# A change to a kernel

A Trainium2 kernel in Tile for eight cores. Each change is traced through the code before it is run; then its result is given, and at the end why.

## The inputs

From the reference program:

~~~python
D_MODEL = 1024
BATCH = 1
SEQ = 1024
DEPTH = 1
MIX_WIDTH = D_MODEL
ATTN_WIDTH = MIX_WIDTH // 2
CONV_WIDTH = MIX_WIDTH - ATTN_WIDTH
DIFF_HEAD_DIM = 64
V_HEAD_DIM = 2 * DIFF_HEAD_DIM
N_ATTN_HEADS = ATTN_WIDTH // V_HEAD_DIM
CONV_KERNEL = 31
FFN_HIDDEN = ((-(-8 * D_MODEL // 3) + 255) // 256) * 256
PLE_DIM = 256
Q_BLOCK = 128
IN_COLS = 3 * ATTN_WIDTH + 2 * CONV_WIDTH
EPS = 1e-6
kernel_name = "hybrid_diffattn_conformer_conv_block"
_drawn_inputs = setup_float32
def setup_float32(seed: int = 0) -> dict:
    key = jax.random.key(0)
    ks = jax.random.split(key, 24)
    f32 = jnp.float32
    def nrm(k, shape, scale):
        return jax.random.normal(k, shape, f32) * scale
    def gain(k, shape):
        return 1.0 + 0.05 * jax.random.normal(k, shape, f32)
    L = DEPTH
    return {
        "x": nrm(ks[0], (BATCH, SEQ, D_MODEL), 1.0),
        "p": nrm(ks[1], (DEPTH, BATCH, SEQ, PLE_DIM), 1.0),
        "attn_norm": gain(ks[2], (L, D_MODEL)),
        "w_in": nrm(ks[3], (L, D_MODEL, IN_COLS), D_MODEL ** -0.5),
        "q_norm": gain(ks[4], (L, DIFF_HEAD_DIM)),
        "k_norm": gain(ks[5], (L, DIFF_HEAD_DIM)),
        "lambda_q1": nrm(ks[6], (L, DIFF_HEAD_DIM), 0.1),
        "lambda_k1": nrm(ks[7], (L, DIFF_HEAD_DIM), 0.1),
        "lambda_q2": nrm(ks[8], (L, DIFF_HEAD_DIM), 0.1),
        "lambda_k2": nrm(ks[9], (L, DIFF_HEAD_DIM), 0.1),
        "head_norm": gain(ks[10], (L, V_HEAD_DIM)),
        "conv_w": nrm(ks[11], (L, CONV_KERNEL, CONV_WIDTH), CONV_KERNEL ** -0.5),
        "conv_b": nrm(ks[12], (L, CONV_WIDTH), 0.02),
        "conv_ln_g": gain(ks[13], (L, CONV_WIDTH)),
        "conv_ln_b": nrm(ks[14], (L, CONV_WIDTH), 0.02),
        "w_out": nrm(ks[15], (L, MIX_WIDTH, D_MODEL), MIX_WIDTH ** -0.5),
        "ffn_norm": gain(ks[16], (L, D_MODEL)),
        "w_gate": nrm(ks[17], (L, D_MODEL, FFN_HIDDEN), D_MODEL ** -0.5),
        "w_up": nrm(ks[18], (L, D_MODEL, FFN_HIDDEN), D_MODEL ** -0.5),
        "w_down": nrm(ks[19], (L, FFN_HIDDEN, D_MODEL), FFN_HIDDEN ** -0.5),
        "ple_norm": gain(ks[20], (L, D_MODEL)),
        "w_ple_gate": nrm(ks[21], (L, D_MODEL, D_MODEL), D_MODEL ** -0.5),
        "w_ple_proj": nrm(ks[22], (L, PLE_DIM, D_MODEL), PLE_DIM ** -0.5),
    }
def setup_float32(seed=0):
    import zlib
    import numpy as np
    out = dict(_drawn_inputs(seed))
    spreads = {}
    factors = {'lambda_q1': 184.04,
     'lambda_k2': 200.0,
     'conv_b': 4.334,
     'conv_ln_g': 2.72,
     'conv_ln_b': 7.948,
     'ple_norm': 26.15,
     'q_norm': 4.344,
     'k_norm': 3.82,
     'head_norm': 2.886,
     'lambda_k1': 8.0,
     'ffn_norm': 2.883}
    for name, (base, spread) in spreads.items():
        noise = np.random.default_rng([zlib.crc32(name.encode()), seed]).standard_normal(out[name].shape)
        drawn = base * np.exp(spread * noise) if base else spread * noise
        out[name] = __import__('jax').numpy.asarray(drawn.astype(out[name].dtype))
    for name, factor in factors.items():
        out[name] = (out[name] * factor).astype(out[name].dtype)
    return out
def setup_inputs():
    return {k: jnp.asarray(v).astype(jnp.bfloat16) for k, v in setup_float32(0).items()}
~~~

## The kernel

This version passes the check below. Parts that the changes do not touch are left out, as marked.

~~~python
import contextlib
import numpy as np
import ml_dtypes
from concourse import bass, mybir
from concourse.libnrt import (
    TRN2_NUM_CORES_PER_NODE,
    PhysicalAddress,
    get_dma_mask_from_physical,
    logical_to_physical_core_id,
)
NODE = TRN2_NUM_CORES_PER_NODE
BF = mybir.dt.bfloat16
F32 = mybir.dt.float32
F16 = mybir.dt.float16
AX = mybir.AxisListType.X
# ... lines 16 to 21 left out
EPS = 1e-6
G8 = [list(range(8))]
def input_shard_spec():
    return {}
def const_tables():
# ... lines 27 to 29 left out
    per = np.zeros((8, 128, 8), np.float32)
    for pid in range(8):
        h, half = pid // 2, pid % 2
        slope = 2.0 ** (-8.0 * (h + 1) / 4)
        per[pid, :, 0] = -slope
        per[pid, :, 1] = slope * (1.0 if half == 0 else -1.0)
        per[pid, :, 2] = -512.0 * slope
        per[pid, :, 3] = 1.0 if half == 0 else 0.0
        per[pid, :, 4] = 1.0 if half == 1 else 0.0
        per[pid, :, 5] = -0.5
    return b16.astype(ml_dtypes.bfloat16), eye.astype(np.float16), f32, per
def node_tables():
    return {par: [logical_to_physical_core_id(lg, par, trn_type="TRN2") for lg in range(NODE)] for par in (0, 1)}
def kernel(tc, ins, outs):
    nc = tc.nc
    T = node_tables()
# ... lines 46 to 51 left out
    per_d = nc.inline_tensor(per_np, name="per_c")
    def arms():
        for arm in tc.SwitchCoreId([POOL], n=n_arms):
            tab = T[arm.node_id_4 & 1]
            yield arm, tab, tab.index(arm.pa.phys)
    def send_to(cc, arm, dst_phys, o, i, sem):
        pa = PhysicalAddress.from_phys(dst_phys)
        cc.remote_dma(o, i, remote_sem=sem, pid=pa.pnc, routing_id=pa.rid,
                      dma_engine_mask=get_dma_mask_from_physical(arm.pa.phys, dst_phys))
    def send_partner(cc, o, i, sem):
        for arm, tab, me in arms():
            send_to(cc, arm, tab[me ^ 1], o, i, sem)
    def after(inst, dep):
        if dep is not None:
            tc.add_manual_dep(inst.ins, dep.ins.name, mybir.DependencyInfo(mybir.DependencyClass.Sync, mybir.DependencyReason.DATA), reason="pace")
    x = ins["x"]
    w_in = ins["w_in"]
    with contextlib.ExitStack() as st:
        cp = st.enter_context(tc.sbuf_pool(name="const", bufs=1))
        wp = st.enter_context(tc.sbuf_pool(name="wts", bufs=1))
        sp = st.enter_context(tc.sbuf_pool(name="work", bufs=1))
        sp2 = st.enter_context(tc.sbuf_pool(name="work2", bufs=2))
        ps = st.enter_context(tc.psum_pool(name="ps", bufs=2))
        psw = st.enter_context(tc.psum_pool(name="psw", bufs=1))
        pid = nc.sync.partition_id()
        pid_a = nc.scalar.partition_id()
        pid_p = nc.gpsimd.partition_id()
        hh_s, half_s = nc.sync.snap(pid // 2), nc.sync.snap(pid % 2)
        hh_a = nc.scalar.snap(pid_a // 2)
        hh_p = nc.gpsimd.snap(pid_p // 2)
        xall = sp.tile([128, 4, 1024], BF, name="xall", tag="e1")
        xt = [xall[:, t, :] for t in range(4)]
        wqkv = sp.tile([128, 8, 3, 128], BF, name="wqkv", tag="wqkv")
        wag = sp.tile([128, 2, 8, 128], BF, name="wag", tag="wag")
        def w_cols(hh, s):
            return w_in[0, :, bass.ds(hh * 128 + s * 512, 128)].rearrange("(kt p) c -> p kt c", p=128)
        lam4 = cp.tile([128, 4, 64], BF, name="lam4")
        for i, nm in enumerate(("lambda_q1", "lambda_k1", "lambda_q2", "lambda_k2")):
            nc.scalar.dma_start(out=lam4[:, i, :], in_=ins[nm][0:1, :].broadcast_to([128, 64]))
        for t in range(4):
# ... lines 92 to 97 stand in the diff
        nc.gpsimd.dma_start(out=gA[:], in_=ins["attn_norm"][0, :].rearrange("(t c) -> c t", c=128))
        b16 = cp.tile([128, 256], BF, name="b16")
        nc.gpsimd.dma_start(out=b16[:], in_=b16_d[:, :])
# ... lines 101 to 108 stand in the diff
            nc.sync.dma_start(out=vec[64 * m:64 * m + 64, 0:1], in_=ins["q_norm"][0:1, :].rearrange("o c -> c o"))
            nc.sync.dma_start(out=vec[64 * m:64 * m + 64, 1:2], in_=ins["k_norm"][0:1, :].rearrange("o c -> c o"))
        nc.sync.dma_start(out=wag[:, 1], in_=w_cols(hh_s, 4))
        nc.sync.dma_start(out=wag[:, 0], in_=w_cols(hh_s, 3))
        f32c = cp.tile([128, 256], F32, name="f32c")
        nc.sync.dma_start(out=f32c[:], in_=f32_d[:, :])
        identf, onesf = f32c[:, 0:128], f32c[:, 128:256]
        gH = cp.tile([128, 128], BF, name="gH")
        nc.sync.dma_start(out=gH[:], in_=ins["head_norm"][0:1, :].broadcast_to([128, 128]))
        nc.sync.dma_start(out=vec[:, 3:4], in_=ins["conv_b"][0:1, bass.ds(hh_s * 128, 128)].rearrange("o c -> c o"))
        nc.sync.dma_start(out=vec[:, 4:8], in_=ins["conv_ln_g"][0, :].rearrange("(t c) -> c t", c=128))
        nc.sync.dma_start(out=vec[:, 8:12], in_=ins["conv_ln_b"][0, :].rearrange("(t c) -> c t", c=128))
        xr = sp.tile([128, 1024], BF, name="xr")
        pr = sp.tile([128, 256], BF, name="pr")
        for a in range(2):
            nc.sync.dma_start(out=pr[64 * a:64 * a + 64, :], in_=ins["p"][0, 0, bass.ds(pid * 64 + 512 * a, 64), :])
            nc.sync.dma_start(out=xr[64 * a:64 * a + 64, :], in_=x[0, bass.ds(pid * 64 + 512 * a, 64), :])
        wpp = wp.tile([128, 2, 1024], BF, name="wpp")
        nc.sync.dma_start(out=wpp[:], in_=ins["w_ple_proj"][0].rearrange("(kt p) d -> p kt d", p=128))
        wo = wp.tile([128, 8, 1024], BF, name="wo")
        gF = cp.tile([128, 1024], BF, name="gF")
        gP = cp.tile([128, 8], BF, name="gP")
        nc.sync.dma_start(out=gP[:], in_=ins["ple_norm"][0, :].rearrange("(t c) -> c t", c=128))
        wg = wp.tile([128, 8, HALF], BF, name="wg")
        wu = wp.tile([128, 8, HALF], BF, name="wu")
        wd = wp.tile([128, NJ, 1024], BF, name="wd")
        wpg = wp.tile([128, 8, 1024], BF, name="wpg")
        def bulk(gate):
            todo = []
            wo_v = ins["w_out"][0].rearrange("(kt p) d -> p kt d", p=128)
            wpg_v = ins["w_ple_gate"][0].rearrange("(kt p) d -> p kt d", p=128)
            for i in (2, 3, 0, 1):
                todo.append((wo[:, 2 * i:2 * i + 2, :], wo_v[:, 2 * i:2 * i + 2, :]))
            todo.append((gF[:], ins["ffn_norm"][0:1, :].broadcast_to([128, 1024])))
            for j0 in range(0, NJ, 2):
                j1 = min(NJ, j0 + 2)
                for wt, nm in ((wg, "w_gate"), (wu, "w_up")):
                    todo.append((wt[:, :, 128 * j0:128 * j1],
                                 ins[nm][0, :, bass.ds(half_s * HALF + 128 * j0, 128 * (j1 - j0))].rearrange("(kt p) f -> p kt f", p=128)))
            for j0 in range(0, NJ, 2):
                j1 = min(NJ, j0 + 2)
                todo.append((wd[:, j0:j1, :], ins["w_down"][0, bass.ds(half_s * HALF + 128 * j0, 128 * (j1 - j0)), :].rearrange("(j p) d -> p j d", p=128)))
            for i in range(4):
                todo.append((wpg[:, 2 * i:2 * i + 2, :], wpg_v[:, 2 * i:2 * i + 2, :]))
# ... lines 153 to 159 left out
        st.enter_context(tc.manual_schedule(engines={mybir.EngineType.PE, mybir.EngineType.Activation, mybir.EngineType.DVE, POOL}))
        def pow_half(out_, in_, eps):
            nc.gpsimd.tensor_scalar(in_, in_, eps, None, op0=ALU.add)
            nc.gpsimd.tensor_tensor(out=out_, in0=in_, in1=nhalf[:, 0:in_.shape[-1]], op=ALU.pow)
        nhalf = cp.tile([128, 8], F32, name="nhalf")
        nc.vector.memset(nhalf[:], -0.5)
        zt = sp.tile([128, 512], BF, name="zt")
        nc.vector.memset(zt[:], 0.0)
        wps = ps.tile([128, 512], F32, name="wps", tag="s")
        def warm(n):
            for i in range(n):
                nc.tensor.matmul(wps[:], lhsT=zt[:, 0:128], rhs=zt[:], start=True, stop=True)
        def keep(dst, n):
            for i in range(n):
                nc.tensor.matmul(dst, lhsT=zt[:, 0:128], rhs=zt[:, 0:dst.shape[-1]], start=False, stop=False)
        warm(20)
        iot = sp.tile([128, 896], F32, name="iot", tag="x1")
        nc.gpsimd.iota(iot[:], pattern=[[-1, 896]], base=384, channel_multiplier=1, allow_small_or_imprecise_dtypes=True)
        hT = sp.tile([128, 8, 512], F16, name="hT", tag="e0")
        kT = sp.tile([128, 512], F16, name="kT")
        kTp = sp.tile([128, 512], F16, name="kTp")
        qT = sp.tile([128, 512], F16, name="qT")
        vu = sp.tile([128, 544], BF, name="vu")
        vup = sp.tile([128, 544], BF, name="vup")
        gv = cp.tile([128, 16], F32, name="gv")
        cwt = cp.tile([128, 32], BF, name="cwt")
        diag = sp.tile([128, 31, 128], BF, name="diag", tag="e1")
        strip = cp.tile([128, 2, 896], F32, name="strip")
        tps, pqs, qks, rms, sqs = {}, {}, {}, {}, {}
        def A0(t):
            junk = sp2.tile([128, 1024], BF, name="junk", tag="hN")
            ms = sp2.tile([128, 1], F32, name="ms")
            nc.scalar.activation(junk[:], xt[t], ACT.Square, scale=1.0 / 32, accum_out=ms[:])
            rs2 = sp2.tile([128, 1], F32, name="rs2")
            pow_half(rs2[:], ms[:], EPS)
            return rs2
        def A1(t, rs2):
            hb = sp2.tile([128, 1024], F16, name="hb")
            nc.vector.tensor_scalar(hb[:], xt[t], rs2[:], None, op0=ALU.mult)
            tags = ("m", "c") if t % 2 == 0 else ("wa", "wb")
            tps[t] = [psw.tile([128, w, 128], F16, name="tp", tag=tg_) for w, tg_ in zip((NA, 8 - NA), tags)]
            for k in range(8):
                dst = tps[t][0][:, k, :] if k < NA else tps[t][1][:, k - NA, :]
                nc.tensor.transpose(dst, hb[:, k * 128:(k + 1) * 128], e16[:])
        def Bv(t, act):
            rows = slice(t * 128, (t + 1) * 128)
            if act:
                for k in range(NA):
                    nc.scalar.activation(hT[:, k, rows], tps[t][0][:, k, :], ACT.Copy, scale=gAf[:, k:k + 1])
            else:
# ... lines 210 to 226 stand in the diff
            sm = sp2.tile([128, 4], F32, name="sm")
            nc.vector.reduce_sum(sm[:], sqs[t][:], axis=AX)
            nc.vector.tensor_scalar(sm[:], sm[:], EPS, None, op0=ALU.add)
# ... lines 230 to 239 stand in the diff
            nc.scalar.activation(kT[:, t * 128:(t + 1) * 128], qks[t][:, 1, :], ACT.Copy, scale=gv[:, 1:2])
            nc.scalar.activation(qT[:, t * 128:(t + 1) * 128], qks[t][:, 0, :], ACT.Copy, scale=gv[:, 0:1])
        def diag_taps(t0, t1):
            n = t1 - t0
            nc.gpsimd.tensor_tensor(out=diag[:, t0:t1, :], in0=bc(identb, [128, n, 128], 1), in1=bc(cwt[:, t0:t1], [128, n, 128], 2), op=ALU.mult)
        def diag_act(t0, t1):
            for t in range(t0, t1):
                nc.scalar.activation(diag[:, t, :], identb, ACT.Copy, scale=cwf[:, t:t + 1])
        lp = sp.tile([128, 2, 64], F32, name="lp")
        ls = sp.tile([128, 2], F32, name="ls")
        le = sp.tile([128, 2], F32, name="le")
        lam = cp.tile([128, 8], F32, name="lam")
# ... lines 252 to 276 stand in the diff
        nc.vector.tensor_copy(gAf[:], gA[:])
        A1(0, rs0)
        rs2_ = A0(2)
        cwp = psw.tile([128, 32], BF, name="cwp", tag="wa")
        nc.tensor.transpose(cwp[:, 0:31], cw[:], identb[0:31, 0:31])
        warm(1)
        cwf = cp.tile([128, 32], F32, name="cwf")
        rs3 = A0(3)
        nc.scalar.activation(cwf[:, 0:31], cwp[:, 0:31], ACT.Copy, scale=0.5)
        nc.scalar.copy(cwt[:, 0:31], cwf[:, 0:31])
        A1(1, rs1)
        Bv(0, False)
        diag_taps(0, 4)
        warm(4)
        A1(2, rs2_)
        Bv(1, True)
        diag_taps(4, 8)
        warm(2)
# ... lines 295 to 349 stand in the diff
        kTs = (kT, kTp)
        vs = (vu, vup)
        yT = sp.tile([128, 8, 64], BF, name="yT")
# ... lines 353 to 369 stand in the diff
            nc.scalar.activation(P8[:, qt % 2, m, :], sb8[:, m].rearrange("p a b -> p (a b)"), ACT.Exp, bias=mns[qt, m][:], scale=-1.0, accum_out=zzs[qt][:, m:m + 1])
        def W(qt):
            rz = sp2.tile([128, 2], F32, name="rz")
            nc.vector.reciprocal(rz[:], zzs[qt][:])
            nc.vector.tensor_tensor(rz[:], rz[:], cc2[:], op=ALU.mult)
            D = sp2.tile([128, 2, 128], BF, name="D")
            for m in range(2):
                nc.vector.tensor_scalar(D[:, m, :], identb, rz[:, m:m + 1], None, op0=ALU.mult)
            Ds[qt] = D
        def Wm(qt):
            D = Ds[qt]
            W_ = [psw.tile([128, 4, 128], F32, name="W", tag=tg_) for tg_ in ("wa", "wb")]
            for k in range(8):
                for m in range(2):
                    nc.tensor.matmul(W_[k // 4][:, k % 4, :], lhsT=P8[:, qt % 2, m, k * 128:(k + 1) * 128], rhs=D[:, m, :], start=(m == 0), stop=(m == 1))
            wTs[qt] = (sp2.tile([128, 8, 128], BF, name="wT", tag="wT"), W_)
# ... lines 386 to 392 stand in the diff
            for k in range(8):
                nc.tensor.matmul(po[:], lhsT=wT[:, k, :], rhs=vs[k // 4][:, (k % 4) * 128:(k % 4 + 1) * 128], start=(k == 0), stop=(k == 7))
            osq = sp2.tile([128, 128], F32, name="osq")
            oss = sp2.tile([128, 1], F32, name="oss")
            nc.scalar.activation(osq[:], po[:], ACT.Square, scale=128 ** -0.5, accum_out=oss[:])
            orss[qt] = sp2.tile([128, 1], F32, name="ors")
            pow_half(orss[qt][:], oss[:], epso[:])
        def O2(qt):
            on = sp2.tile([128, 128], BF, name="on")
            nc.vector.scalar_tensor_tensor(on[:], pos[qt][:], orss[qt][:], gH[:], op0=ALU.mult, op1=ALU.mult)
            pT_ = psw.tile([128, 128], BF, name="poT", tag="m")
            nc.tensor.transpose(pT_[:], on[:], identb)
            nc.scalar.activation(oT[:, 2 * qt:2 * qt + 2, :].rearrange("p a b -> p (a b)"), pT_[:], ACT.Copy, scale=1.0 - (0.8 - 0.6))
        pcs = {}
        def conv(t0, t1):
            if t0 == 0:
                pcs["pc"] = psw.tile([128, 512], F32, name="pc", tag="c")
            pc = pcs["pc"]
            for tap in range(t0, t1):
# ... lines 412 to 457 stand in the diff
        dab = sp.tile([128, 2, 128], F32, name="dab")
        z = sp.tile([128, 4, 128], F16, name="z", tag="z")
        tz = sp.tile([128, 4, 128], F32, name="tz", tag="tz")
# ... lines 461 to 467 stand in the diff
                    nc.tensor.matmul(pst[:, i:i + 1], lhsT=src[:, t, :], rhs=o512, start=(t == 0), stop=(t == 3))
            nc.vector.tensor_copy(mv[:, 0:2], pst[:])
            nc.vector.scalar_tensor_tensor(mv[:, 2:3], mv[:, 0:1], -1.0, mv[:, 0:1], op0=ALU.mult, op1=ALU.mult)
            nc.vector.tensor_tensor(mv[:, 3:4], mv[:, 1:2], mv[:, 2:3], op=ALU.add)
            nc.vector.tensor_scalar(mv[:, 3:4], mv[:, 3:4], 0.0, None, op0=ALU.max)
            pow_half(mv[:, 4:5], mv[:, 3:4], EPS)
        def LN2():
            nc.vector.scalar_tensor_tensor(mv[:, 5:6], mv[:, 0:1], -1.0, mv[:, 4:5], op0=ALU.mult, op1=ALU.mult)
            for i in range(2):
                nc.vector.tensor_scalar(dab[:, i, :], identf, mv[:, 4 + i:5 + i], None, op0=ALU.mult)
            pab = lnp["pab"] = psw.tile([128, 2, 128], F32, name="pab", tag="c")
            nc.tensor.matmul(pab[:].rearrange("p a b -> p (a b)"), lhsT=onesf, rhs=dab[:].rearrange("p a b -> p (a b)"), start=True, stop=True)
        def LN3():
# ... lines 481 to 486 stand in the diff
        def LN4():
            nc.vector.scalar_tensor_tensor(cT[:], tz[:], 1.0, z[:], op0=ALU.add, op1=ALU.mult)
        o4 = oR[:].rearrange("p (t a) f -> p t (a f)", a=2)
        pph = sp.tile([128, 1024], F32, name="pph", tag="wqkv")
        def w_out(base):
            for t in range(4):
                lh = cT[:, t, :] if base == 4 else o4[:, t, :]
                for n in range(2):
                    nc.tensor.matmul(po1[n][:], lhsT=lh, rhs=wo[:, base + t, n * 512:(n + 1) * 512],
# ... lines 496 to 528 stand in the diff
        mse = sp.tile([128, 1], F32, name="mse")
        rsd = sp.tile([128, 1], F32, name="rsd")
        dg = sp.tile([128, 128], F16, name="dg")
        hs = [slice(0, 512), slice(512, 1024)]
        for n in range(2):
            nc.vector.tensor_tensor(x1[:, hs[n]], po1[n][:], xr[:, hs[n]], op=ALU.add)
            nc.scalar.activation(sj[:, hs[n]], x1[:, hs[n]], ACT.Square, scale=1.0 / 32, accum_out=ssq[:, n:n + 1])
        nc.vector.tensor_tensor(x1g[:, hs[0]], x1[:, hs[0]], gF[:, hs[0]], op=ALU.mult)
        nc.vector.tensor_tensor(mse[:], ssq[:, 0:1], ssq[:, 1:2], op=ALU.add)
# ... lines 538 to 546 stand in the diff
                nc.tensor.matmul(tp[:, k, :], lhsT=x1g[:, (4 * n + k) * 128:(4 * n + k + 1) * 128], rhs=dg[:], start=True, stop=True)
            if n == 0:
# ... lines 549 to 557 stand in the diff
        def gate_up(g, rows):
            if g not in gus:
                gus[g] = ps.tile([128, 2, 2, 256], F32, name="gu_ps", tag="s")
            gu = gus[g]
            r0, r1 = rows
            for i, j in enumerate(groups[g]):
                for b, wt in ((0, wg), (1, wu)):
                    for k in range(8):
                        nc.tensor.matmul(gu[:, i, b, 128 * r0:128 * r1], lhsT=wt[:, k, j * 128:(j + 1) * 128], rhs=h2[:, r0:r1, k, :],
                                         start=(k == 0), stop=(k == 7))
        def act(g):
            n = len(groups[g])
            j0 = groups[g][0]
            sl = sp2.tile([128, 2, 256], F32, name="silu", tag="wT")
            nc.scalar.activation(sl[:, 0:n, :], gus[g][:, 0:n, 0, :], ACT.Silu)
            nc.vector.tensor_tensor(actT[:, j0:j0 + n].rearrange("p j a b -> p j (a b)"), gus[g][:, 0:n, 1, :], sl[:, 0:n, :], op=ALU.mult)
        def down(pd, g, r):
            for j in groups[g]:
                for n in range(2):
                    nc.tensor.matmul(pd[n], lhsT=actT[:, j, r, :], rhs=wd[:, j, n * 512:(n + 1) * 512], start=(j == 0), stop=(j == NJ - 1))
        ev = [sp.tile([128, 8, 512], BF, name=f"ev{n}", tag=f"e{n}") for n in range(2)]
        for n in range(2):
            nc.gpsimd.memset(ev[n][:], 0.0)
        gate_up(0, (0, 1))
        gate_up(1, (0, 1))
        gate_up(0, (1, 2))
        act(0)
        gate_up(1, (1, 2))
        act(1)
        pdp = [psw.tile([128, 512], F32, name="pdp", tag=tg_)[:] for tg_ in ("wa", "wb")]
        gPf = cp.tile([128, 8], F32, name="gPf")
        nc.vector.tensor_copy(gPf[:], gP[:])
        for g in range(2, 6):
            gate_up(g, (0, 2))
            act(g)
            down(pdp, g - 2, 1)
            for k in (2 * g - 4, 2 * g - 3):
                nc.vector.tensor_scalar(wpg[:, k, :], wpg[:, k, :], gPf[:, k:k + 1], None, op0=ALU.mult)
        down(pdp, 4, 1)
        pdo = [psw.tile([128, 512], F32, name="pdo", tag="mc"[n]) for n in range(2)]
        def down_own(n, j0, j1):
            for j in range(j0, j1):
                nc.tensor.matmul(pdo[n][:], lhsT=actT[:, j, 0, :], rhs=wd[:, j, n * 512:(n + 1) * 512], start=(j == 0), stop=(j == NJ - 1))
# ... lines 601 to 612 stand in the diff
        x2b = sp2.tile([128, 1024], BF, name="x2b", tag="hb")
        h3T = sp.tile([128, 8, 128], BF, name="h3T", tag="tg")
        ssp = sp.tile([128, 2], F32, name="ssp")
        msp = sp.tile([128, 1], F32, name="msp")
        rsp = sp.tile([128, 2], F32, name="rsp")
        sjp = sp2.tile([128, 1024], BF, name="sjp", tag="hN")
# ... lines 619 to 625 stand in the diff
            for k in range(4):
# ... lines 627 to 650 stand in the diff
                                  in_=ev[n][64 * a:64 * a + 64, :, :])
~~~

## The check

Each version is built for the chip and then run in the instruction-level simulator with its race detector on. The run must end, and the outputs must be finite and agree with the reference within bounds. A version can fail by a data race, a semaphore race, a deadlock, NaN or inf, wrong values, a read of memory that it has not written, or a refusal by the build. The simulator fills memory that was never written with NaN and refuses most reads of bytes that still belong to an earlier tile. Tile gives a tile its slot at its first write; tiles of one tag take their slots in the order in which the code first writes them, while other ready work may be reordered; a deadlock over slots is found when the kernel is built. The race detector takes semaphore waits and drains, with what follows from them, as order. Queue order serves between TensorE's matmuls and transposes, except in the row-tile case below; on another engine it does not order a compute instruction's write after an earlier compute instruction's read, whatever the distance. It also counts as data races, when nothing orders them, two engines on one PSUM bank and 32-partition quadrant, reads included; two matmuls from different row tiles of one tiling mode into one bank and quadrant; and two Pool instructions in which different Q7 cores both read or both write the same 16 partitions, the cores being counted from each operand's start partition. A wait on an engine's compute instruction covers its earlier compute instructions. Most reads of SBUF or PSUM bytes last written under another tensor's name are refused, padding included.

## Change 1, to the kernel above

~~~diff
--- before.py
+++ after.py
@@ -92,6 +92,8 @@
             nc.sync.dma_start(out=xt[t], in_=x[0, bass.ds(half_s * 512 + t * 128, 128), :])
         for s in (1, 0, 2):
             nc.sync.dma_start(out=wqkv[:, :, s, :], in_=w_cols(hh_s, s))
+        per = cp.tile([128, 8], F32, name="per")
+        nc.gpsimd.dma_start(out=per[:], in_=per_d[bass.ds(pid_p, 1), :, :].rearrange("o p c -> (o p) c"))
         e16 = cp.tile([128, 128], F16, name="e16")
         nc.gpsimd.dma_start(out=e16[:], in_=e16_d[:, :])
         gA = cp.tile([128, 8], BF, name="gA")
@@ -101,8 +103,6 @@
         identb, o512 = b16[:, 0:128], b16[:, 128:129]
         cw = cp.tile([31, 128], BF, name="cw")
         nc.gpsimd.dma_start(out=cw[:], in_=ins["conv_w"][0, :, bass.ds(hh_p * 128, 128)])
-        per = cp.tile([128, 8], F32, name="per")
-        nc.gpsimd.dma_start(out=per[:], in_=per_d[bass.ds(pid_p, 1), :, :].rearrange("o p c -> (o p) c"))
         nslope, a_sl, b_sl, m0, m1 = (per[:, i:i + 1] for i in range(5))
         vec = cp.tile([128, 16], BF, name="vec")
         for m in range(2):
@@ -210,17 +210,19 @@
                 nc.vector.tensor_tensor(hT[:, 0:NA, rows], tps[t][0][:], bc(gA[:, 0:NA], [128, NA, 128], 2), op=ALU.mult)
             nc.vector.tensor_tensor(hT[:, NA:8, rows], tps[t][1][:], bc(gA[:, NA:8], [128, 8 - NA, 128], 2), op=ALU.mult)
         def Q(t):
-            if t % 2 == 0:
-                pqs[t] = ps.tile([128, 2, 512], F32, name="pq2", tag="s")
-            pq = pqs[t - t % 2][:, t % 2, 0:256]
+            if t < 2:
+                pqs[t] = ps.tile([128, 512], F32, name="pq", tag="s")
+            else:
+                pqs[t] = psw.tile([128, 512], F32, name="pq", tag="mc"[t - 2])
+            pq = pqs[t][:, 0:256]
             for k in range(8):
                 nc.tensor.matmul(pq, lhsT=hT[:, k, t * 128:(t + 1) * 128], rhs=wqkv[:, k, 0:2].rearrange("p s c -> p (s c)"), start=(k == 0), stop=(k == 7))
         def SQ(t):
-            sqs[t] = sp2.tile([128, 4, 64], F32, name="sq")
-            nc.scalar.activation(sqs[t][:].rearrange("p a b -> p (a b)"), pqs[t - t % 2][:, t % 2, 0:256], ACT.Square, scale=0.125)
+            sqs[t] = sp.tile([128, 4, 64], F32, name=f"sq{t}")
+            nc.scalar.activation(sqs[t][:].rearrange("p a b -> p (a b)"), pqs[t][:, 0:256], ACT.Square, scale=0.125)
         def V(t):
             if t == 0:
-                pqs["v"] = psw.tile([128, 4, 128], F32, name="pv", tag="c")
+                pqs["v"] = psw.tile([128, 4, 128], F32, name="pv", tag="wb")
             for k in range(8):
                 nc.tensor.matmul(pqs["v"][:, t, :], lhsT=hT[:, k, t * 128:(t + 1) * 128], rhs=wqkv[:, k, 2], start=(k == 0), stop=(k == 7))
         def R(t):
@@ -230,10 +232,10 @@
             rms[t] = sp2.tile([128, 4], F32, name="rm")
             nc.gpsimd.tensor_tensor(out=rms[t][:], in0=sm[:], in1=nhalf[:, 0:4], op=ALU.pow)
         def M(t):
-            pq = pqs[t - t % 2][:, t % 2, 0:256]
+            pq = pqs[t][:, 0:256]
             qk = sp2.tile([128, 4, 64], F16, name="qk")
             nc.vector.tensor_tensor(qk[:], pq.rearrange("p (a b) -> p a b", a=4), bc(rms[t][:], [128, 4, 64], 2), op=ALU.mult)
-            qks[t] = psw.tile([128, 2, 128], F16, name="qkp", tag="wa" if t % 2 == 0 else "wb")
+            qks[t] = psw.tile([128, 2, 128], F16, name="qkp", tag="wa")
             for i in range(2):
                 nc.tensor.transpose(qks[t][:, i, :], qk[:, 2 * i:2 * i + 2, :].rearrange("p a b -> p (a b)"), e16[:])
         def X(t):
@@ -252,25 +254,36 @@
         cc2 = cp.tile([128, 2], F32, name="cc2")
         epso = cp.tile([128, 1], F32, name="epso")
         U = sp.tile([128, 542], BF, name="U")
-        def proj_T(i):
-            pt = psw.tile([128, 512], F32, name="pt", tag="mc"[i])
-            for k in range(8):
-                nc.tensor.matmul(pt[:], lhsT=wag[:, i, k, :], rhs=hT[:, k, :], start=(k == 0), stop=(k == 7))
-            return pt
+        def proj_T(i, k0, k1):
+            if k0 == 0:
+                pqs["ga"[i]] = ps.tile([128, 512], F32, name="pt", tag="s")
+            pt = pqs["ga"[i]]
+            for k in range(k0, k1):
+                nc.tensor.matmul(pt[:], lhsT=wag[:, 1 - i, k, :], rhs=hT[:, k, :], start=(k == 0), stop=(k == 7))
+        nc.vector.tensor_scalar(strip[:, 0, :], iot[:], nslope, None, op0=ALU.mult)
+        nc.vector.scalar_tensor_tensor(strip[:, 0, :], strip[:, 0, :], -1.0, strip[:, 0, :], op0=ALU.mult, op1=ALU.min)
+        nc.vector.tensor_scalar(strip[:, 1, :], iot[:], a_sl, b_sl, op0=ALU.mult, op1=ALU.add)
         nc.vector.tensor_tensor(lp[:, 0, :], lam4[:, 0, :], lam4[:, 1, :], op=ALU.mult)
         nc.vector.tensor_tensor(lp[:, 1, :], lam4[:, 2, :], lam4[:, 3, :], op=ALU.mult)
         nc.vector.reduce_sum(ls[:], lp[:], axis=AX)
         nc.scalar.activation(le[:], ls[:], ACT.Exp)
-        nc.vector.tensor_tensor(lam[:, 0:1], le[:, 0:1], le[:, 1:2], op=ALU.subtract)
-        nc.vector.tensor_scalar(lam[:, 1:2], lam[:, 0:1], 0.8 - 0.6, None, op0=ALU.add)
-        nc.vector.scalar_tensor_tensor(lam[:, 2:3], lam[:, 1:2], -1.0, lam[:, 1:2], op0=ALU.mult, op1=ALU.max)
-        nc.vector.tensor_scalar(lam[:, 2:3], lam[:, 2:3], 1.0, None, op0=ALU.max)
-        nc.vector.reciprocal(cc2[:, 0:1], lam[:, 2:3])
-        nc.vector.scalar_tensor_tensor(cc2[:, 1:2], lam[:, 1:2], -1.0, cc2[:, 0:1], op0=ALU.mult, op1=ALU.mult)
-        nc.vector.scalar_tensor_tensor(epso[:], cc2[:, 0:1], EPS, cc2[:, 0:1], op0=ALU.mult, op1=ALU.mult)
+        def lam_chain():
+            nc.vector.tensor_tensor(lam[:, 0:1], le[:, 0:1], le[:, 1:2], op=ALU.subtract)
+            nc.vector.tensor_scalar(lam[:, 1:2], lam[:, 0:1], 0.8 - 0.6, None, op0=ALU.add)
+            nc.vector.scalar_tensor_tensor(lam[:, 2:3], lam[:, 1:2], -1.0, lam[:, 1:2], op0=ALU.mult, op1=ALU.max)
+            nc.vector.tensor_scalar(lam[:, 2:3], lam[:, 2:3], 1.0, None, op0=ALU.max)
+            nc.vector.reciprocal(cc2[:, 0:1], lam[:, 2:3])
+            nc.vector.scalar_tensor_tensor(cc2[:, 1:2], lam[:, 1:2], -1.0, cc2[:, 0:1], op0=ALU.mult, op1=ALU.mult)
+            nc.vector.scalar_tensor_tensor(epso[:], cc2[:, 0:1], EPS, cc2[:, 0:1], op0=ALU.mult, op1=ALU.mult)
         def diag_dve(t0, t1):
             for t in range(t0, t1):
                 nc.vector.tensor_scalar(diag[:, t, :], identb, cwf[:, t:t + 1], None, op0=ALU.mult)
+        stk = contextlib.ExitStack()
+        def opened(outs_, n, stream=None):
+            stk.close()
+            kw = {} if stream is None else {"stream": stream}
+            return stk.enter_context(tc.collective(replica_groups=G8, shared_outs=outs_, sems=n, **kw))
+        cc = opened([kTp[:], vup[:]], 2, "pair")
         rs0 = A0(0)
         rs1 = A0(1)
         gAf = cp.tile([128, 8], F32, name="gAf")
@@ -295,55 +308,46 @@
         A1(3, rs3)
         Bv(2, True)
         diag_taps(8, 12)
-        Q(0)
         Bv(3, True)
-        SQ(0)
-        R(0)
-        Q(1)
-        SQ(1)
-        R(1)
-        Q(2)
-        SQ(2)
-        R(2)
-        M(0)
+        for t in range(3):
+            Q(t)
+            SQ(t)
+            R(t)
         Q(3)
         SQ(3)
+        M(0)
         R(3)
         nc.vector.tensor_scalar(gv[:, 0:1], vec[:, 0:1], 0.125, None, op0=ALU.mult)
         nc.vector.tensor_copy(gv[:, 1:2], vec[:, 1:2])
         V(0)
         V(1)
+        X(0)
         M(1)
+        X(1)
         V(2)
         V(3)
-        nc.scalar.activation(strip[:, 1, :], iot[:], ACT.Identity, scale=a_sl, bias=b_sl)
-        X(0)
-        nc.scalar.activation(strip[:, 0, :], iot[:], ACT.Abs)
-        X(1)
         M(2)
-        nc.scalar.copy(vu[:, 0:512], pqs["v"][:].rearrange("p a b -> p (a b)"))
         X(2)
+        proj_T(0, 0, 5)
         M(3)
         X(3)
-        pg = proj_T(1)
-        nc.scalar.activation(strip[:, 0, :], strip[:, 0, :], ACT.Copy, scale=nslope)
+        proj_T(0, 5, 8)
+        nc.scalar.copy(vu[:, 0:512], pqs["v"][:].rearrange("p a b -> p (a b)"))
         tg = sp.tile([128, 512], F32, name="tg", tag="tg")
-        nc.scalar.activation(tg[:], pg[:], ACT.Tanh, scale=0.5)
+        nc.scalar.activation(tg[:], pqs["g"][:], ACT.Tanh, scale=0.5)
         diag_dve(20, 26)
-        nc.vector.tensor_copy(gv[:, 3:4], vec[:, 3:4])
-        nc.vector.tensor_scalar(gv[:, 4:12], vec[:, 4:12], 0.5, None, op0=ALU.mult)
-        pa_ = proj_T(0)
-        nc.vector.scalar_tensor_tensor(U[:, 15:527], tg[:], 1.0, pa_[:], op0=ALU.add, op1=ALU.mult)
+        lam_chain()
+        proj_T(1, 0, 8)
+        nc.vector.scalar_tensor_tensor(U[:, 15:527], tg[:], 1.0, pqs["a"][:], op0=ALU.add, op1=ALU.mult)
         nc.vector.tensor_copy(vu[:, 512:528], U[:, 15:31])
         nc.vector.tensor_copy(vu[:, 528:544], U[:, 511:527])
         diag_act(26, 31)
-        with tc.collective(replica_groups=G8, shared_outs=[kTp[:], vup[:]], sems=2, stream="pair") as cc:
-            send_partner(cc, kTp[:], kT[:], cc.sems[0])
-            diag_taps(12, 16)
-            cc.wait_inc(cc.sems[0], 16, acquire=[kTp[:]])
-            send_partner(cc, vup[:], vu[:], cc.sems[1])
-            diag_taps(16, 20)
-            cc.wait_inc(cc.sems[1], 16, acquire=[vup[:]])
+        send_partner(cc, kTp[:], kT[:], cc.sems[0])
+        diag_taps(12, 16)
+        cc.wait_inc(cc.sems[0], 16, acquire=[kTp[:]])
+        send_partner(cc, vup[:], vu[:], cc.sems[1])
+        diag_taps(16, 20)
+        cc.wait_inc(cc.sems[1], 16, acquire=[vup[:]])
         oT = sp.tile([128, 8, 64], BF, name="oT")
         sb8 = sp.tile([128, 2, 2, 512], F32, name="sb8", tag="sb8")
         P8 = sp.tile([128, 2, 2, 1024], BF, name="P8", tag="P8")
@@ -353,17 +357,18 @@
         yR = sp.tile([128, 8, 64], BF, name="yR")
         oR = sp.tile([128, 8, 64], BF, name="oR")
         zzs, Ds, wTs, pos, orss, mns = {}, {}, {}, {}, {}, {}
+        Ss = {}
         def S(qt, m):
             if m == 0:
                 zzs[qt] = sp2.tile([128, 2], F32, name="zz")
-            S_ = ps.tile([128, 2, 512], F32, name="S", tag="s")
+            Ss[qt, m] = ps.tile([128, 2, 512], F32, name="S", tag="s")
             for b in range(2):
-                nc.tensor.matmul(S_[:, b, :], lhsT=qT[64 * m:64 * m + 64, qt * 128:(qt + 1) * 128],
+                nc.tensor.matmul(Ss[qt, m][:, b, :], lhsT=qT[64 * m:64 * m + 64, qt * 128:(qt + 1) * 128],
                                  rhs=kTs[b][64 * m:64 * m + 64, :], start=True, stop=True)
+        def TT(qt, m):
             off = 384 - 128 * qt
-            sb_ = sb8[:, m]
             mn = sp.tile([128, 1], F32, name=f"mn{qt}{m}")
-            nc.vector.tensor_tensor_reduce(out=sb_, in0=S_[:], in1=strip[:, :, off:off + 512], scale=-1.0, scalar=3.0e38,
+            nc.vector.tensor_tensor_reduce(out=sb8[:, m], in0=Ss[qt, m][:], in1=strip[:, :, off:off + 512], scale=-1.0, scalar=3.0e38,
                                            op0=ALU.add, op1=ALU.min, accum_out=mn[:])
             mns[qt, m] = mn
         def X_(qt, m):
@@ -386,7 +391,10 @@
         def E(qt):
             wT, W_ = wTs[qt]
             nc.scalar.copy(wT[:, 0:4, :], W_[0][:])
-            nc.vector.tensor_copy(wT[:, 4:8, :], W_[1][:])
+            if qt == 3:
+                nc.vector.tensor_copy(wT[:, 4:8, :], W_[1][:])
+            else:
+                nc.scalar.copy(wT[:, 4:8, :], W_[1][:])
         def O1(qt):
             wT, _ = wTs[qt]
             po = pos[qt] = psw.tile([128, 128], F32, name="po", tag="m")
@@ -412,46 +420,61 @@
                 nc.tensor.matmul(pc[:], lhsT=diag[:, tap, :], rhs=U[:, tap:tap + 512], start=(tap == 0), stop=(tap == 30))
             if t1 == 31:
                 nc.scalar.activation(yT[:].rearrange("p a b -> p (a b)"), pc[:], ACT.Identity, bias=gv[:, 3:4])
+        cc = opened([yR[:]], 1)
         S(0, 0)
+        TT(0, 0)
+        X_(0, 0)
         S(0, 1)
-        X_(0, 0)
+        TT(0, 1)
         X_(0, 1)
         S(1, 0)
+        TT(1, 0)
         nc.vector.tensor_scalar(U[:, 0:15], vup[:, 529:544], m1, None, op0=ALU.mult)
         halo = nc.vector.tensor_scalar(U[:, 527:542], vup[:, 512:527], m0, None, op0=ALU.mult)
         bulk(halo)
-        conv(0, 5)
+        S(1, 1)
+        conv(0, 8)
         W(0)
-        S(1, 1)
+        TT(1, 1)
         X_(1, 0)
         Wm(0)
-        conv(5, 11)
         E(0)
+        conv(8, 12)
         X_(1, 1)
         S(2, 0)
-        conv(11, 16)
+        TT(2, 0)
+        conv(12, 14)
         O1(0)
         W(1)
         S(2, 1)
+        TT(2, 1)
         X_(2, 0)
+        conv(14, 18)
         Wm(1)
-        conv(16, 24)
+        conv(18, 22)
         E(1)
         O2(0)
         X_(2, 1)
         S(3, 0)
-        conv(24, 31)
+        TT(3, 0)
+        conv(22, 26)
         O1(1)
         W(2)
         S(3, 1)
+        TT(3, 1)
         X_(3, 0)
+        conv(26, 31)
         Wm(2)
         E(2)
         O2(1)
         X_(3, 1)
-        with tc.collective(replica_groups=G8, shared_outs=[yR[:]], sems=1) as cc:
-            inc = cc.remote_dma_broadcast_einops(yR[:], yT[:], remote_sem=cc.sems[0], rearrange="R p S f -> S p R f")
-            cc.wait_inc(cc.sems[0], inc, acquire=[yR[:]])
+        inc = cc.remote_dma_broadcast_einops(yR[:], yT[:], remote_sem=cc.sems[0], rearrange="R p S f -> S p R f")
+        cc.wait_inc(cc.sems[0], inc, acquire=[yR[:]])
+        cc = opened([oR[:]], 1)
+        wsc = ps.tile([128, 512], F32, name="wsc", tag="s")
+        def fill(n):
+            for i in range(n):
+                nc.tensor.matmul(wsc[:], lhsT=zt[:, 0:128], rhs=zt[:], start=True, stop=True)
         y4 = yR[:].rearrange("p (t a) f -> p t (a f)", a=2)
         ysq = sp.tile([128, 4, 128], BF, name="ysq")
         mv = sp.tile([128, 8], F32, name="mv")
@@ -461,7 +484,6 @@
         cT = sp.tile([128, 4, 128], BF, name="cT")
         lnp = {}
         def LN1():
-            nc.scalar.activation(ysq[:], y4, ACT.Square)
             pst = psw.tile([128, 2], F32, name="pst", tag="c")
             for i, src in enumerate((y4, ysq)):
                 for t in range(4):
@@ -481,6 +503,7 @@
             pab = lnp["pab"]
             nc.vector.tensor_tensor(tz[:], y4, bc(pab[:, 0, :], [128, 4, 128], 1), op=ALU.mult)
             nc.vector.tensor_tensor(z[:], tz[:], bc(pab[:, 1, :], [128, 4, 128], 1), op=ALU.add)
+        def LN3b():
             for t in range(4):
                 nc.vector.tensor_scalar(z[:, t, :], z[:, t, :], gv[:, 4 + t:5 + t], gv[:, 8 + t:9 + t], op0=ALU.mult, op1=ALU.add)
             nc.scalar.activation(tz[:], z[:], ACT.Tanh)
@@ -496,33 +519,38 @@
                                      start=(base == 4 and t == 0), stop=(base == 0 and t == 3))
         O1(2)
         W(3)
+        nc.scalar.activation(ysq[:], y4, ACT.Square)
         Wm(3)
+        LN1()
         E(3)
+        fill(2)
         O2(2)
+        LN2()
         O1(3)
-        LN1()
+        LN3()
+        fill(5)
         O2(3)
-        LN2()
+        LN3b()
+        LN4()
         po1 = [psw.tile([128, 512], F32, name="po1", tag=tg_) for tg_ in ("wa", "wb")]
-        with tc.collective(replica_groups=G8, shared_outs=[oR[:]], sems=1) as cc:
-            inc = cc.remote_dma_broadcast_einops(oR[:], oT[:], remote_sem=cc.sems[0], rearrange="R p S f -> S p R f")
-            pT_ps = psw.tile([128, 2, 128], BF, name="pT_ps", tag="m")
-            for k in range(2):
-                nc.tensor.transpose(pT_ps[:, k, :], pr[:, k * 128:(k + 1) * 128], identb)
-            pT = sp.tile([128, 2, 128], BF, name="pT")
-            nc.scalar.copy(pT[:], pT_ps[:])
-            LN3()
-            LN4()
-            pp = ps.tile([128, 2, 512], F32, name="pp", tag="s")
-            for k in range(2):
-                for n in range(2):
-                    nc.tensor.matmul(pp[:, n, :], lhsT=pT[:, k, :], rhs=wpp[:, k, n * 512:(n + 1) * 512], start=(k == 0), stop=(k == 1))
-            w_out(4)
-            nc.scalar.mul(pph[:], pp[:].rearrange("p a b -> p (a b)"), 0.5)
-            cc.wait_inc(cc.sems[0], inc, acquire=[oR[:]])
+        inc = cc.remote_dma_broadcast_einops(oR[:], oT[:], remote_sem=cc.sems[0], rearrange="R p S f -> S p R f")
+        pT_ps = psw.tile([128, 2, 128], BF, name="pT_ps", tag="m")
+        for k in range(2):
+            nc.tensor.transpose(pT_ps[:, k, :], pr[:, k * 128:(k + 1) * 128], identb)
+        pT = sp.tile([128, 2, 128], BF, name="pT")
+        nc.scalar.copy(pT[:], pT_ps[:])
+        fill(2)
+        pp = ps.tile([128, 2, 512], F32, name="pp", tag="s")
+        for k in range(2):
+            for n in range(2):
+                nc.tensor.matmul(pp[:, n, :], lhsT=pT[:, k, :], rhs=wpp[:, k, n * 512:(n + 1) * 512], start=(k == 0), stop=(k == 1))
+        w_out(4)
+        nc.scalar.mul(pph[:], pp[:].rearrange("p a b -> p (a b)"), 0.5)
+        cc.wait_inc(cc.sems[0], inc, acquire=[oR[:]])
+        h2 = sp.tile([128, 2, 8, 128], F16, name="h2", tag="wag")
+        cc = opened([h2[:, 1]], 1, "h2")
         w_out(0)
         x1 = sp.tile([128, 1024], F32, name="x1", tag="x1")
-        h2 = sp.tile([128, 2, 8, 128], F16, name="h2", tag="wag")
         ssq = sp.tile([128, 2], F32, name="ssq")
         sj = sp2.tile([128, 1024], BF, name="sj", tag="hN")
         x1g = sp2.tile([128, 1024], BF, name="x1g", tag="hb")
@@ -538,9 +566,7 @@
         pow_half(rsd[:], mse[:], EPS)
         nc.vector.tensor_tensor(x1g[:, hs[1]], x1[:, hs[1]], gF[:, hs[1]], op=ALU.mult)
         nc.vector.tensor_scalar(dg[:], identf, rsd[:], None, op0=ALU.mult)
-        wsc = ps.tile([128, 512], F32, name="wsc", tag="s")
-        for i in range(10):
-            nc.tensor.matmul(wsc[:], lhsT=zt[:, 0:128], rhs=zt[:], start=True, stop=True)
+        fill(11)
         for n in range(2):
             tp = psw.tile([128, 4, 128], F32, name="tpn", tag="mc"[n])
             for k in range(4):
@@ -549,9 +575,10 @@
                 nc.scalar.copy(h2[:, 0, 0:4, :], tp[:])
             else:
                 nc.vector.tensor_copy(h2[:, 0, 4:8, :], tp[:])
-        with tc.collective(replica_groups=G8, shared_outs=[h2[:, 1]], sems=1, stream="h2") as cc:
-            send_partner(cc, h2[:, 1], h2[:, 0], cc.sems[0])
-            cc.wait_inc(cc.sems[0], 16, acquire=[h2[:, 1]])
+        send_partner(cc, h2[:, 1], h2[:, 0], cc.sems[0])
+        cc.wait_inc(cc.sems[0], 16, acquire=[h2[:, 1]])
+        rdp = sp.tile([128, 1024], BF, name="rdp", tag="tz")
+        cc = opened([rdp[:]], 1, "fd")
         actT = sp.tile([128, NJ, 2, 128], BF, name="actT", tag="sb8")
         groups = [(0, 1), (2, 3), (4, 5), (6, 7), (8, 9), (10,)]
         gus = {}
@@ -601,12 +628,11 @@
         down_own(0, 0, 3)
         down(pdp, 5, 1)
         fdp = sp.tile([128, 1024], BF, name="fdp", tag="z")
-        rdp = sp.tile([128, 1024], BF, name="rdp", tag="tz")
         nc.scalar.copy(fdp[:, 0:512], pdp[0])
         nc.vector.tensor_copy(fdp[:, 512:1024], pdp[1])
-        with tc.collective(replica_groups=G8, shared_outs=[rdp[:]], sems=1, stream="fd") as cc:
-            send_partner(cc, rdp[:], fdp[:], cc.sems[0])
-            cc.wait_inc(cc.sems[0], 16, acquire=[rdp[:]])
+        send_partner(cc, rdp[:], fdp[:], cc.sems[0])
+        cc.wait_inc(cc.sems[0], 16, acquire=[rdp[:]])
+        cc = opened([ev[0][:], ev[1][:]], 2, "fin")
         down_own(0, 3, NJ)
         down_own(1, 0, NJ)
         x2 = sp.tile([128, 1024], F32, name="x2", tag="P8")
@@ -619,7 +645,7 @@
         fo = [sp.tile([128, 512], BF, name=f"fo{n}") for n in range(2)]
         for n in range(2):
             nc.vector.tensor_tensor(x1[:, hs[n]], x1[:, hs[n]], rdp[:, hs[n]], op=ALU.add)
-        pgt = ps.tile([128, 2, 512], F32, name="pgt", tag="s")
+        pgt = [ps.tile([128, 512], F32, name="pgt", tag="s") for n in range(2)]
         for n in range(2):
             nc.vector.tensor_tensor(x2b[:, hs[n]], pdo[n][:], x1[:, hs[n]], op=ALU.add)
             tp = psw.tile([128, 4, 128], BF, name="tpb", tag=("wa", "wb")[n])
@@ -627,24 +653,27 @@
                 nc.tensor.transpose(tp[:, k, :], x2b[:, (4 * n + k) * 128:(4 * n + k + 1) * 128], identb)
             nc.scalar.copy(h3T[:, 4 * n:4 * n + 4, :], tp[:])
             nc.vector.tensor_tensor(x2[:, hs[n]], pdo[n][:], x1[:, hs[n]], op=ALU.add)
+        for n in range(2):
             nc.scalar.activation(sjp[:, hs[n]], x2[:, hs[n]], ACT.Square, scale=1.0 / 32, accum_out=ssp[:, n:n + 1])
         nc.vector.tensor_tensor(msp[:], ssp[:, 0:1], ssp[:, 1:2], op=ALU.add)
         pow_half(rsp[:, 0:1], msp[:], EPS)
         nc.gpsimd.tensor_scalar(rsp[:, 1:2], rsp[:, 0:1], 0.5, None, op0=ALU.mult)
         for n, k0 in ((0, 0), (1, 0), (0, 4), (1, 4)):
             for k in range(k0, k0 + 4):
-                nc.tensor.matmul(pgt[:, n, :], lhsT=h3T[:, k, :], rhs=wpg[:, k, n * 512:(n + 1) * 512], start=(k == 0), stop=(k == 7))
+                nc.tensor.matmul(pgt[n][:], lhsT=h3T[:, k, :], rhs=wpg[:, k, n * 512:(n + 1) * 512], start=(k == 0), stop=(k == 7))
         for n in range(2):
             th = sp2.tile([128, 512], F32, name="th", tag="wT")
-            nc.scalar.activation(th[:], pgt[:, n, :], ACT.Tanh, scale=rsp[:, 1:2])
+            nc.scalar.activation(th[:], pgt[n][:], ACT.Tanh, scale=rsp[:, 1:2])
             nc.vector.scalar_tensor_tensor(th[:], th[:], 1.0, pph[:, hs[n]], op0=ALU.add, op1=ALU.mult)
             nc.vector.tensor_tensor(fo[n][:], th[:], x2[:, hs[n]], op=ALU.add)
-            with tc.collective(replica_groups=G8, shared_outs=[ev[n][:]], sems=1, stream=f"fin{n}") as cc:
-                for arm, tab, me in arms():
-                    send_to(cc, arm, tab[me - me % 8], ev[n][:, me % 8, :], fo[n][:], cc.sems[0])
-                    if me % 8 == 0:
-                        tot = sum(bin(get_dma_mask_from_physical(tab[me + r], tab[me])).count("1") for r in range(8))
-                        cc.wait_inc(cc.sems[0], tot, acquire=[ev[n][:]])
+            for arm, tab, me in arms():
+                send_to(cc, arm, tab[me - me % 8], ev[n][:, me % 8, :], fo[n][:], cc.sems[n])
+        for arm, tab, me in arms():
+            if me % 8 == 0:
+                tot = sum(bin(get_dma_mask_from_physical(tab[me + r], tab[me])).count("1") for r in range(8))
+                for n in range(2):
+                    cc.wait_inc(cc.sems[n], tot, acquire=[ev[n][:]])
+        stk.close()
         for n in range(2):
             for a in range(2):
                 nc.sync.dma_start(out=out[0, 512 * a:512 * a + 512, 512 * n:512 * n + 512].rearrange("(r i) c -> i r c", i=64),
~~~

### Trace

1. The hunks in order.
- `per` is loaded earlier on the Pool queue.
- `Q` uses four one-bank tiles, in `s`, `s`, `m`, `c`. `SQ` uses four `sp` tiles, `V` moves to `wb`, and `qkp` is always in `wa`.
- `proj_T` moves to tag `s`, is split by k, and indexes `wag[:, 1 - i]`.
- `strip` is built on DVE. The lambda lines become `lam_chain`. `opened` holds the collectives open.
- The projection section is reordered; two `gv` writes and the ACT strip lines go.
- `S` is split into `S` and `TT`. `E` uses ACT for qt below 3. The attention order changes.
- `fill` with `wsc`, `LN3b` and the `ysq` square move. `h2` and `rdp` are allocated earlier.
- `pgt` becomes two tiles, and the final collective has two semaphores.

2. `per` and `strip`. `nslope` is `per[:, 0:1]` and the DMA on `nc.gpsimd` writes all of `per`. DVE writes `strip[:, 0] = nslope*iot`, then `min(-s, s)`, which is -slope*|iot|, the value that Abs followed by the scale gave. Row 1 is `iot*a_sl + b_sl`, as before. All operands are in SBUF with start partition 0. This closes at `op0=ALU.mult, op1=ALU.min`.

3. PSUM slots for Q. `wps` holds the first `s` slot and its last matmul is in `warm(2)`. `pq0` takes the second and `pq1` the first. `pq2` takes `m` after `Bv(2, True)` has read `tps[2]`, and `pq3` takes `c`, also after `Bv(2, True)`. `pv` takes `wb` after `Bv(3, True)`. `qkp` for t = 0, 1, 2, 3 all take `wa`; each follows X(t-1) in code, and `M(3)` stands after `X(2)`. The `g` tile takes `pq0`'s slot, freed by `M(0)`; the `a` tile takes `pq1`'s, freed by `M(1)`. No cycle appears.

4. Could `rms` deadlock? It has two slots, and `R(2)` is written before `M(0)`, which frees slot 0. The Pool pow of `R(2)` waits for the DVE multiply of `M(0)`. That multiply needs only `rms[0]` and `pq0`, and the DVE work ahead of it is the sums of R(0) to R(2). `sm` of `R(2)` needs the Pool pow of `R(0)`. So the chain moves. `R(3)` against `M(1)` has the same form and also moves.

5. `proj_T(0, …)` reads `wag[:, 1]` into `pqs["g"]`, which Tanh reads; `proj_T(1, …)` reads `wag[:, 0]` into `pqs["a"]`, which the U line reads. Starts and stops fall at k = 0 and k = 7. The split 0..5, 5..8 covers all eight, and the tile between does not share its bank with the `wa` transposes.

6. Removed lines: `nc.vector.tensor_copy(gv[:, 3:4], vec[:, 3:4])` and `nc.vector.tensor_scalar(gv[:, 4:12], vec[:, 4:12], 0.5, …)`. Does any line take over these columns? The `gv` writes that remain in print are `gv[:, 0:1]` and `gv[:, 1:2]` beside `V(0)`. `lam_chain` writes `lam`, `cc2` and `epso` only. The added lines of every later hunk hold no `gv` write. Lines 153 to 159 are left out, but they are unchanged and stand before `gv = cp.tile([128, 16], F32, name="gv")`; nothing printed suggests that they write it.

7. Who reads these columns? `conv(26, 31)` reaches t1 = 31 and issues `nc.scalar.activation(yT…, pc[:], ACT.Identity, bias=gv[:, 3:4])`. `LN3b` reads `gv[:, 4 + t:5 + t]` and `gv[:, 8 + t:9 + t]` for t = 0 (columns 4, 8) to t = 3 (columns 7, 11). All nine columns lack a writer. `gv` is in the `cp` pool under its own tag, so no earlier tile's values stand there. The bias read at tap 30 meets bytes that were never written, filled with NaN. Were the read let through, `yT` would be NaN, would be broadcast into `yR`, and would pass through `LN1` into the output.

8. Attention slots. S(qt, 0) and S(qt, 1) alternate over the two `s` slots. S(1,0) follows TT(0,0) and S(1,1) follows TT(0,1). `sb8[:, 0]` is rewritten by TT(1,0) after X_(0,0). The row tiles m = 0 and m = 1 write different slots, and a slot is reused only after a DVE read. `E(0)` stands before `Wm(1)`. `po` and `poT` alternate in `m` in code order. No cycle or shared bank shows.

9. `wsc` takes S(3,0)'s slot after TT(3,0), and `pp` takes the other. `wsc` ends with `fill(11)`, ahead of `gate_up(0, (0, 1))`. `po1` follows `E(3)`. `pst` and `pab` use `c` after `pc`.

10. Collectives. `opened` closes the old context before entering the next. `h2` reuses `wag` after the last `proj_T`, and `rdp` reuses `tz` after `LN4`. `ev` is memset before the `fin` context opens. The final waits use `cc.sems[0]` and `cc.sems[1]` with separate totals, so no foreign increment can meet either one.

11. Weighing. The placement and ordering changes close on the printed lines. The missing writes of `gv[:, 3:4]` and `gv[:, 4:12]` are certain on every schedule, and the first of them is met at the convolution's bias. The forecast is a failure by a read of memory never written. The nearest alternative label is NaN, since such bytes are filled with NaN.

Verdict before the run: it reads memory that it has not written, or goes out of bounds (chance of passing: 3 in 100).

### Result

The version read memory that it had not written, or went out of bounds.

~~~text
concourse.bass_interp.WorkerFailure: Worker process crashed during simulation: 1 (exit code 1), 2 (exit code 1), 3 (exit code 1), 4 (exit code 1), 5 (exit code 1), 6 (exit code 1), 7 (exit code 1), 8 (exit code 1)
Worker 1 raised RuntimeError: Attempt to read data for sbuf tensor gv_208 (id: 37) accessed memory that's uninitialized
(The other workers' errors are in this exception's `raised`, and on stderr.)
~~~

## Trying a fix

Steps 6 and 7 found this. The message's `gv_208` is `gv`, whose columns 3 to 11 lost both writers; it names no column, but `bias=gv[:, 3:4]` is the first printed reader left without one. The repair has to supply both writes, ahead of `conv` and `LN3b`.

~~~diff
--- before.py
+++ after.py
@@ -337,4 +337,6 @@
         nc.scalar.activation(tg[:], pqs["g"][:], ACT.Tanh, scale=0.5)
         diag_dve(20, 26)
+        nc.vector.tensor_copy(gv[:, 3:4], vec[:, 3:4])
+        nc.vector.tensor_scalar(gv[:, 4:12], vec[:, 4:12], 0.5, None, op0=ALU.mult)
         lam_chain()
         proj_T(1, 0, 8)
~~~

The two DVE writes cover columns 3 to 11 and stand before every reader, so Tile orders the ACT bias and the DVE scalars after them. They read `vec`, loaded by earlier DMAs, and need no new slot, PSUM bank or SBUF space. The remaining risk is a second fault hidden behind the first, in the attention order or in the collectives that now stay open; steps 8 to 10 show none, so a pass is likely. Chance of passing: 83 in 100.

The patched version passed the check.

The run confirms the cause: with both `gv` writes back, the read of unwritten memory is gone and no second fault shows; the patched version was not run on a chip. The patch cures the fault, since the bias and the halved values really arrive. It takes back only the loss of two lines, and every move of the change stays. No run tested a hunk alone, so none is proven singly.

## Why change 1 failed

The rule comes from the check's text on a read of memory that the version has not written: bytes read as a bias or a scalar must be written before they are read, and a write to other columns of the same tile does not serve. Before the change, both writes stood after `diag_dve(20, 26)`, ahead of `conv` and `LN3`, and so protected the readers.

A chip would be harmed too (not run): by the code, the bias, scale and offset would be whatever bytes lay in `gv`.

The trace in hindsight. The forecast was right. Step 6 decided it by searching the printed lines for another writer, and step 7 followed the columns to their readers; both hold.

Step 10 is loose where it speaks of "separate totals": both final waits take the one `tot` of their arm, and only the semaphores are separate.

Step 6 rested partly on left-out lines, which it set aside because they stand before the allocation of `gv`; the message, with the patched run, settles that doubt. The patched version, which differs by the two restored lines alone, settles for the simulator that the slot orders of steps 3, 4, 8 and 9 and the collectives of step 10 bring no reported deadlock or race; it does not show which slot each tile took. Which column was read first stays unnamed in the message.

To carry over. When a change reorders a long section, match each removed line that writes part of a tile with a kept or added line that writes the same columns ahead of their readers. Where none exists, follow those columns to their readers.
